# A change to a kernel

A Trainium2 kernel in Tile for eight cores. Each change is traced through the code before it is run; then its result is given, and at the end why.

## The inputs

From the reference program:

~~~python
D_MODEL = 2048
BATCH = 1
SEQ = 512
DEPTH = 1
GRID_W = 64
CTX_LEN = 256
CHUNK = 128
ROWS_PER_CHUNK = CHUNK // GRID_W
MIX_W = D_MODEL
A_WIDTH = MIX_W // 2
A_HEADS = 8
A_HEAD_DIM = A_WIDTH // A_HEADS
B_WIDTH = MIX_W - A_WIDTH
B_HEADS = 4
B_DV = B_WIDTH // B_HEADS
B_DK = B_DV // 2
B_KEY_W = B_HEADS * B_DK
GATE_RANK = 16
GATE_TAU = 16.0
FFN_HIDDEN = -(-8 * D_MODEL // (3 * 256)) * 256
P_IN = 2 * A_WIDTH + 2 * B_KEY_W + 2 * B_WIDTH + 2 * GATE_RANK
EPS = 1e-6
kernel_name = 'hybrid_gmlp_gla_prefix_dit'
_drawn_inputs = setup_float32
def setup_float32(seed: int = 0) -> dict:
    key = jax.random.key(0)
    ks = iter(jax.random.split(key, 32))
    f32 = jnp.float32
    def nrm(shape, scale=1.0):
        return jax.random.normal(next(ks), shape, f32) * scale
    def gain(shape):
        return 1.0 + nrm(shape, 0.05)
    L = DEPTH
    return {
        'x': nrm((BATCH, SEQ, D_MODEL)),
        'c': nrm((BATCH, D_MODEL)),
        'ctx': nrm((BATCH, CTX_LEN, D_MODEL)),
        'c_ctx': nrm((D_MODEL,)),
        'w_mod': nrm((L, D_MODEL, 6 * D_MODEL), 0.5 * D_MODEL ** -0.5),
        'b_mod': nrm((L, 6 * D_MODEL), 0.01),
        'g_pre_mix': gain((L, D_MODEL)),
        'g_post_mix': gain((L, D_MODEL)),
        'g_pre_ffn': gain((L, D_MODEL)),
        'g_post_ffn': gain((L, D_MODEL)),
        'w_in': nrm((L, D_MODEL, P_IN), D_MODEL ** -0.5),
        'gmlp_ln_g': gain((L, A_WIDTH)),
        'gmlp_ln_b': nrm((L, A_WIDTH), 0.01),
        'gmlp_ws': nrm((L, A_HEADS, CHUNK, CHUNK), CHUNK ** -0.5),
        'gmlp_bs': gain((L, A_HEADS, CHUNK)),
        'gla_wd2_fwd': nrm((L, GATE_RANK, B_KEY_W), GATE_RANK ** -0.5),
        'gla_bd_fwd': nrm((L, B_KEY_W), 0.1),
        'gla_wd2_bwd': nrm((L, GATE_RANK, B_KEY_W), GATE_RANK ** -0.5),
        'gla_bd_bwd': nrm((L, B_KEY_W), 0.1),
        'gla_out_g': gain((L, B_WIDTH)),
        'w_out': nrm((L, MIX_W, D_MODEL), MIX_W ** -0.5),
        'w_ffn_in': nrm((L, D_MODEL, 2 * FFN_HIDDEN), D_MODEL ** -0.5),
        'w_ffn_out': nrm((L, FFN_HIDDEN, D_MODEL), FFN_HIDDEN ** -0.5),
    }
def setup_float32(seed=0):
    import zlib
    import numpy as np
    out = dict(_drawn_inputs(seed))
    spreads = {}
    factors = {'ctx': 2.773,
     'c_ctx': 4.233,
     'b_mod': 3.519,
     'g_post_mix': 3.499,
     'g_pre_ffn': 2.853,
     'g_post_ffn': 3.79,
     'gmlp_ln_g': 6.208,
     'gmlp_ln_b': 64.0,
     'gmlp_bs': 6.447,
     'gla_wd2_fwd': 3.473,
     'gla_bd_fwd': 8.0,
     'gla_wd2_bwd': 2.837,
     'gla_bd_bwd': 8.0,
     'gla_out_g': 6.951}
    for name, (base, spread) in spreads.items():
        noise = np.random.default_rng([zlib.crc32(name.encode()), seed]).standard_normal(out[name].shape)
        drawn = base * np.exp(spread * noise) if base else spread * noise
        out[name] = __import__('jax').numpy.asarray(drawn.astype(out[name].dtype))
    for name, factor in factors.items():
        out[name] = (out[name] * factor).astype(out[name].dtype)
    return out
def setup_inputs():
    return {k: jnp.asarray(v).astype(jnp.bfloat16) for k, v in setup_float32(0).items()}
~~~

## The kernel

This version passes the check below. Parts that the changes do not touch are left out, as marked.

~~~python
import contextlib
import numpy as np
import concourse.bass as bass
from concourse import mybir
BF = mybir.dt.bfloat16
F32 = mybir.dt.float32
AF = mybir.ActivationFunctionType
OP = mybir.AluOpType
ORDERED = {mybir.EngineType.Activation, mybir.EngineType.SP, mybir.EngineType.Pool, mybir.EngineType.PE}
RG = [list(range(8))]
D = 2048
KT = 16
EPS = 1e-6
CLAMP = 38.0
HID = 704
WARM = 14
DBG = {}
def input_shard_spec():
    return {"w_ffn_out": (None, None, ("core_a", "core_b", "hbm"))}
def _decay_tables():
    t = np.arange(128)
    tabs = np.zeros((128, 2, 640), np.float32)
    for d in range(2):
        def span(lo, hi):
            return ((t >= lo) & (t < hi)).astype(np.float32)
# ... lines 26 to 65 left out
C_TOT = C_TAB + 1280
C_MF = C_TOT + 2
C_W = C_MF + 256
class Mem:
    def __init__(self, pool):
        self.pool, self.n = pool, 0
    def at(self, off, shape, dt, name):
        return self.pool.tile(list(shape), dt, name=name, tag=name, offset=off)
def kernel(tc, ins, outs):
# ... lines 75 to 85 left out
    with tc.sbuf_pool(name="small", bufs=1) as sm, tc.sbuf_pool(name="big", bufs=1) as bigp, \
            tc.psum_pool(name="psum", bufs=8) as pp, contextlib.ExitStack() as order:
        order.enter_context(tc.manual_schedule(engines=ORDERED))
        def ps(shape, dt=F32):
            return pp.tile(list(shape), dt, name="ps", tag="ps")
        def t(shape, dt, name, bufs=None):
            if bufs:
                return sm.tile(list(shape), dt, name=name, tag=name, bufs=bufs)
            return sm.tile(list(shape), dt, name=name, tag=name)
# ... lines 95 to 124 left out
        W_D, W_K, W_VV, W_V, W_Q = 0, 32, 160, 288, 416
        def ldw(dst0, n, src, parts=1):
            kn = KT // parts
            for p in range(parts):
                dma(out=win[:, kn * p:kn * p + kn, dst0:dst0 + n], in_=wi[0, 128 * kn * p:128 * kn * (p + 1), src].rearrange("(k p) c -> p k c", p=128))
        def ldm(kh, m):
            dma(out=wm1[kh][m][:], in_=wmod[0, 1024 * kh:1024 * kh + 1024, bass.ds(pid * 256 + 2048 * m, 256)].rearrange("(k p) c -> p k c", p=128))
# ... lines 132 to 162 left out
        xres = t([128, 4, 256], BF, "xres")
# ... lines 164 to 179 left out
        for m in range(4):
            if m < 3:
                nc.gpsimd.memset(selm[32 * m:32 * m + 1, m, :], 1.0)
            nc.gpsimd.memset(selm[32 * m:32 * m + 1, 3, :], 1.0)
        def rsqrt(dst, src, n=1):
            nc.gpsimd.tensor_tensor(out=dst, in0=src, in1=half_t[0:src.shape[0], 0:n], op=OP.pow)
        c1 = tc.collective(replica_groups=RG, shared_outs=[modT[:], ssall[:]] + [q[:] for q in xg], sems=6)
        cc = c1.__enter__()
# ... lines 188 to 197 left out
        nc.scalar.activation(rs[:], ms[:], AF.Ln, scale=1.0 / D, bias=eps_t[0:96, :])
        nc.scalar.activation(rs[:], rs[:], AF.Exp, scale=-0.5)
        diag = t([96, 96], BF, "diag")
        nc.vector.tensor_scalar(out=diag[:], in0=ident[0:96, 0:96], scalar1=rs[:], scalar2=None, op0=OP.mult)
        qA = [big.at(R6 + 512 * d, [128, 4, 64], BF, "qA%d" % d) for d in range(2)]
        qB = [big.at(R6 + 1024 + 512 * d, [128, 4, 2, 32], BF, "qB%d" % d) for d in range(2)]
# ... lines 204 to 206 left out
        for d in range(2):
            for z in (kA, kB, kD):
                nc.gpsimd.memset(z[d][:], 0.0)
        pcr = ps([128, 32], BF)
        nc.tensor.transpose(pcr[:], rows[0:32, :], ident[0:32, 0:32])
        cs = t([128, 2, KT], BF, "cs")
        nc.scalar.activation(cs[:].rearrange("p c k -> p (c k)"), pcr[:], AF.Silu)
        lnexp()
        crep = t([128, KT, 32], BF, "crep")
        xch = []
        for q in range(4):
# ... lines 218 to 220 left out
            if q % 2 == 0:
                nc.vector.tensor_copy(xsb[q][:], px[:])
            else:
                nc.scalar.copy(xsb[q][:], px[:])
        def send_x(q):
            inc = cc.remote_dma_broadcast_einops(xg[q][:].rearrange("p r k c -> p r (k c)"), xsb[q][:].rearrange("p k c -> p (k c)"), remote_sem=s_x[q], repeat="R p f -> S p R f")
            cc.wait_inc(s_x[q], inc, acquire=[xg[q][:]])
        send_x(0)
        prb = ps([128, 8], BF)
# ... lines 230 to 239 left out
        b1 = t([128, 2], F32, "b1")
        nc.vector.tensor_scalar(out=b1[:], in0=colb[:, 2:4], scalar1=1.0, scalar2=None, op0=OP.add)
        for h in range(2):
            nc.vector.tensor_scalar(out=msend[:, h, 1, :], in0=pm[0][h][:], scalar1=colb[:, h:h + 1], scalar2=None, op0=OP.add)
            nc.vector.tensor_scalar(out=msend[:, h, 0, :], in0=pm[1][h][:], scalar1=b1[:, h:h + 1], scalar2=colb[:, 4 + h:5 + h], op0=OP.add, op1=OP.mult)
        inc = cc.remote_dma_broadcast_einops(modT[:], msend[:].rearrange("p h s c -> p (h s c)"), remote_sem=s_mod, repeat="R p f -> S p R f")
        cc.wait_inc(s_mod, inc, acquire=[modT[:]])
        def ldk(h):
            nc.gpsimd.memset(win[0:1, 8 * h, W_K:W_K + 1], 0.0)
            dma(out=win[:, 8 * h:8 * h + 8, W_K:W_K + 128], in_=wi[0, 1024 * h:1024 * h + 1024, bass.ds((pid // 2) * 128 + 2560, 128)].rearrange("(k p) c -> p k c", p=128))
        send_x(1)
# ... lines 251 to 267 left out
        dma(out=g3b[:], in_=ins["g_post_ffn"][:, bass.ds(pid * 256, 256)].to_broadcast([128, 256]))
        dma(out=xres[:], in_=xd[0, :, bass.ds(pid * 256, 256)].rearrange("(t p) c -> p t c", p=128))
        for m in range(3):
            dma(out=wm2[:, m, :, :], in_=wmod[0, :, bass.ds(pid * 256 + 2048 * (m + 2), 256)].rearrange("(k p) c -> p k c", p=128))
        dma(out=wout[:], in_=ins["w_out"][0, :, bass.ds(pid * 256, 256)].rearrange("(k p) c -> p k c", p=128))
        nc.gpsimd.tensor_copy(crep[:], cs[:, 0, :].unsqueeze(2).to_broadcast([128, KT, 32]))
        for k in range(KT):
            R, h = k // 2, k % 2
            src = xg[k // 4][:, :, k % 4, :]
            for (c0, c1_, w, s0, s1) in ((0, 256, 1, 64, 96), (256, 768, 0, 0, 64)):
                dst = xT[:, k, c0:c1_].rearrange("p (r c) -> p r c", r=8)
                sc, sh = modT[:, R, 4 * h + w:4 * h + w + 1], modT[:, R, 4 * h + 2 + w:4 * h + 3 + w]
                if w == 0 or k >= 9:
                    nc.vector.tensor_scalar(out=dst, in0=src[:, :, s0:s1], scalar1=sc, scalar2=sh, op0=OP.mult, op1=OP.add)
                else:
                    nc.scalar.activation(dst, src[:, :, s0:s1], AF.Identity, scale=sc, bias=sh)
        GOFF = R5
        E1 = [big.at(GOFF + 4096 * d, [128, 4, 4, 128], BF, "E1%d" % d) for d in range(2)]
# ... lines 286 to 293 left out
        Sb = [big.at(GOFF + 25600 + 1024 * d, [128, 4, 128], BF, "Sb%d" % d) for d in range(2)]
        Sc = [big.at(GOFF + 24576 + 512 * d, [128, 128], F32, "Sc%d" % d) for d in range(2)]
        EC = big.at(GOFF + 27648, [128, 2, 2, 128], BF, "EC")
        Dc = [big.at(GOFF + 28672 + 2048 * d, [128, 4, 128], F32, "Dc%d" % d) for d in range(2)]
# ... lines 298 to 301 left out
        def proj(w0, c0, c1_):
            p = ps([128, c1_ - c0])
            for k in range(KT):
                mm(p[:], lhsT=win[:, k, w0:w0 + 128], rhs=xT[:, k, c0:c1_], start=(k == 0), stop=(k == KT - 1))
            return p
        pwm = ps([128, 384])
# ... lines 308 to 310 left out
        def dproj(kk):
            for (pd, c0, c1_) in ((pdx, 256, 768), (pdc, 0, 256)):
                for g4 in range(4):
                    k = 4 * kk + g4
                    mm(pd[32 * g4:32 * g4 + 32, :], lhsT=win[:, k, W_D:W_D + 32], rhs=xT[:, k, c0:c1_], start=(kk == 0), stop=(kk == 3), tile_position=(0, 32 * g4))
        def kproj(kk):
            for (pd, c0, c1_) in ((pkc_, 0, 256), (pkx_, 256, 768)):
                for k in range(4 * kk, 4 * kk + 4):
                    mm(pd[:], lhsT=win[:, k, W_K:W_K + 128], rhs=xT[:, k, c0:c1_], start=(k == 0), stop=(k == KT - 1))
        for kk in range(4):
            dproj(kk)
        nc.scalar.copy(dT[:, 0:256], pdc[:])
        nc.vector.tensor_copy(dT[:, 256:768], pdx[:])
        wd2 = t([128, 256], BF, "wd2")
        pwd = ps([128, 256])
        mm(pwd[:], lhsT=cst[0:32, C_REP:C_REP + 128], rhs=wd2s[:], start=True, stop=True)
        nc.scalar.copy(wd2[:], pwd[:])
        kproj(0)
        kproj(1)
        for pr in range(3):
# ... lines 331 to 336 left out
            nc.scalar.activation(az[:], pl[:], AF.Abs)
            nc.scalar.activation(az[:], az[:], AF.Exp, scale=-1.0)
            nc.scalar.activation(az[:], az[:], AF.Ln, bias=1.0)
            nc.vector.scalar_tensor_tensor(out=la[:, 2 * pr:2 * pr + 2, :], in0=pl[:], scalar=0.0, in1=az[:], op0=OP.min, op1=OP.subtract)
# ... lines 341 to 344 left out
        pk = proj(W_Q, 256, 768)
        nc.vector.tensor_scalar(out=qT[:], in0=pk[:], scalar1=128.0 ** -0.5, scalar2=None, op0=OP.mult)
        tot = t([128, 2, 6], F32, "tot")
        kTv = kT[:].rearrange("p (n i) -> p n i", n=6)
# ... lines 349 to 351 left out
        def mul(o, a, b):
            nc.vector.tensor_tensor(out=o, in0=a, in1=b, op=OP.mult)
        def e1(d, n):
            pe = ps([128, 512])
            mm(pe[:], lhsT=la[:, 2 + n, 128 * d:128 * d + 128], rhs=tabs[:, d, 0:512], start=True, stop=True)
            nc.scalar.activation(E1[d][:, n, :, :].rearrange("p g i -> p (g i)"), pe[:], AF.Exp)
        def ed(d):
            pdd = ps([128, 4, 128])
            for n in range(4):
                mm(pdd[:, n, :], lhsT=la[:, 2 + n, 128 * d:128 * d + 128], rhs=tabs[:, d, 512:640], start=True, stop=True)
            nc.vector.tensor_scalar(out=Dc[d][:], in0=pdd[:], scalar1=CLAMP, scalar2=-CLAMP, op0=OP.min, op1=OP.max)
            nc.scalar.activation(EDq[d][:], Dc[d][:], AF.Exp)
            nc.scalar.activation(EDk[d][:], Dc[d][:], AF.Exp, scale=-1.0)
        def vtile(n):
            pv = ps([128, 256])
            c0 = 256 + 128 * n
            for k in range(KT):
                mm(pv[:], lhsT=xT[:, k, c0:c0 + 128], rhs=win[:, k, W_VV:W_VV + 256], start=(k == 0), stop=(k == KT - 1))
            nc.vector.tensor_copy(vv[:, 2 + n, :], pv[:, 0:128])
            nc.scalar.activation(vg[:, n, :], pv[:, 128:256], AF.Gelu_apprx_tanh)
        def muls(d):
            ql, kl = (64, 0) if d == 0 else (0, 64)
            mul(kI[d][:, 2:6, :], kx, E1[d][:, :, 3, :])
            mul(qI[d][:], qx, E1[d][:, :, 2, :])
            mul(qA[d][:], qx[:, :, ql:ql + 64], E1[d][:, :, 0, ql:ql + 64])
            mul(kA[d][:, :, kl:kl + 64], kx[:, :, kl:kl + 64], E1[d][:, :, 0, kl:kl + 64])
            for b in range(2):
                q0 = 64 * b + (32 if d == 0 else 0)
                k0 = 64 * b + (0 if d == 0 else 32)
                mul(qB[d][:, :, b, :], qx[:, :, q0:q0 + 32], E1[d][:, :, 1, q0:q0 + 32])
                mul(kB[d][:, :, b, k0:k0 + 32], kx[:, :, k0:k0 + 32], E1[d][:, :, 1, k0:k0 + 32])
# ... lines 383 to 400 left out
        for n in range(2):
            for k in range(KT):
                mm(pv[:, n, :], lhsT=xT[:, k, 128 * n:128 * n + 128], rhs=win[:, k, W_VV:W_VV + 128], start=(k == 0), stop=(k == KT - 1))
        nc.vector.tensor_copy(vv[:, 0:2, :], pv[:])
        ed(0)
# ... lines 406 to 414 left out
        gsb = t([128, 256], F32, "gsb")
        nc.scalar.copy(gsb[:], pg4[:])
        def trans(d):
            ptr = ps([128, 8, 128], BF)
            need = [0, 1] + ([2, 3, 4] if d == 0 else [3, 4, 5])
            for n in need:
                nc.tensor.transpose(ptr[:, n, :], kI[d][:, n, :], ident)
            lo, hi = need[2], need[4] + 1
            nc.scalar.copy(kIN[d][:, 0:2, :], ptr[:, 0:2, :])
            nc.scalar.copy(kIN[d][:, lo:hi, :], ptr[:, lo:hi, :])
        def states(d):
            pkc = ps([128, 2, 128])
            for n in range(2):
                mm(pkc[:, n, :], lhsT=kIN[d][:, n, :], rhs=vv[:, n, :], start=True, stop=True)
            pkx = ps([128, 4, 128])
            corder = [0, 1] if d == 0 else [1, 0]
            xorder = [0, 1, 2, 3] if d == 0 else [3, 2, 1, 0]
            for n in xorder[0:3]:
                mm(pkx[:, n, :], lhsT=kIN[d][:, 2 + n, :], rhs=vv[:, 2 + n, :], start=True, stop=True)
            nc.vector.tensor_copy(Sc[d][:], pkc[:, corder[0], :])
            nc.vector.scalar_tensor_tensor(out=Sf[d][xorder[0]][:], in0=Sc[d][:], scalar=tot[:, d, corder[1]:corder[1] + 1], in1=pkc[:, corder[1], :], op0=OP.mult, op1=OP.add)
            for ii, n in enumerate(xorder):
                nc.gpsimd.tensor_copy(Sb[d][:, n, :], Sf[d][n][:])
                if ii < 3:
                    nc.vector.scalar_tensor_tensor(out=Sf[d][xorder[ii + 1]][:], in0=Sf[d][n][:], scalar=tot[:, d, 2 + n:3 + n], in1=pkx[:, n, :], op0=OP.mult, op1=OP.add)
        def scores(d):
            psc = ps([128, 4, 128])
            for n in range(4):
                for b in range(4):
                    mm(psc[:, n, 32 * b:32 * b + 32], lhsT=kD[d][:, n, b, :], rhs=qD[d][:, n, 32 * b:32 * b + 32], start=(n == 0 and b == 0), stop=False)
                for b in range(2):
                    q0 = 64 * b + (32 if d == 0 else 0)
                    mm(psc[:, n, q0:q0 + 32], lhsT=kB[d][:, n, b, :], rhs=qB[d][:, n, b, :], start=False, stop=False)
                ql = 64 if d == 0 else 0
                mm(psc[:, n, ql:ql + 64], lhsT=kA[d][:, n, :], rhs=qA[d][:, n, :], start=False, stop=(n == 3))
            msk = cst[:, C_MF + 128 * d:C_MF + 128 * d + 128].unsqueeze(1).to_broadcast([128, 4, 128])
            nc.vector.tensor_tensor(out=scS[d][:], in0=psc[:], in1=msk, op=OP.mult)
        uT = t([128, 4, 128], BF, "uT")
        gh = t([128, 4, 128], BF, "gh")
        G = t([128, 4, 128], F32, "G")
        def ug(n):
            c0 = 256 + 128 * n
            def proj_t(j):
                p = ps([128, 128])
                for k in range(KT):
                    mm(p[:], lhsT=wug[:, k, 128 * j:128 * j + 128], rhs=xT[:, k, c0:c0 + 128], start=(k == 0), stop=(k == KT - 1))
                return p
            p = proj_t(0)
            nc.scalar.activation(uT[:, n, :], p[:], AF.Gelu_apprx_tanh)
            yield
            p = proj_t(1)
            nc.scalar.activation(gh[:, n, :], p[:], AF.Tanh, scale=0.5)
            nc.vector.scalar_tensor_tensor(out=G[:, n, :], in0=gh[:, n, :], scalar=1.0, in1=p[:], op0=OP.add, op1=OP.mult)
            yield
        def steps(g, n=100):
            for _ in range(n):
                if next(g, "end") == "end":
                    return
        order.close()
        order.enter_context(tc.manual_schedule(engines=ORDERED | {mybir.EngineType.DVE}))
        st = t([128, 4, 6], F32, "st")
        def bn(n):
            nc.vector.bn_stats(st[:, n, :], vg[:, n, :])
        vtile(2)
        bn(0)
        bn(1)
        trans(0)
        vtile(3)
        bn(2)
        trans(1)
        wf = ins["w_ffn_in"]
        wfih = [big.at(r, [128, 8, 2 * HID], BF, "wfi%d" % i) for i, r in enumerate((R1, R2))]
        def ldwfi(h, q, part):
            ks = 1024 * h + 512 * q
            for (o, n, so) in (((0, 352, 0), (768, 352, 8 * HID)) if part == 0 else
                               ((352, 352, 352), (1120, 288, 8 * HID + 352), (704, 64, 8 * HID + 640))):
                dma(out=wfih[h][:, 4 * q:4 * q + 4, o:o + n], in_=wf[0, ks:ks + 512, bass.ds(pid * HID + so, n)].rearrange("(k p) c -> p k c", p=128))
        def gated_ldwfi(h, q, part):
            nc.gpsimd.memset(wfih[h][0:1, 4 * q:4 * q + 4, 352 * part:352 * part + 1], 0.0)
            ldwfi(h, q, part)
        ldwfi(0, 0, 0)
        ldwfi(0, 1, 0)
        pw = ps([128, 128], BF)
        nc.tensor.transpose(pw[:], ws[:], ident)
        wsT = t([128, 128], BF, "wsT")
        wsum = t([1, 128], BF, "wsum")
        nc.vector.tensor_copy(wsT[:], pw[:])
        states(0)
        pws = ps([1, 128])
        mm(pws[:], lhsT=ones[:, 0:1], rhs=wsT[:], start=True, stop=True)
        nc.vector.tensor_copy(wsum[:], pws[:])
        scores(0)
        bn(3)
        states(1)
        scores(1)
        pb = ps([128, 128])
        mm(pb[:], lhsT=lbrow[:], rhs=wsum[:], start=True, stop=False)
        mm(pb[:], lhsT=ones[0:1, :], rhs=bs[:], start=False, stop=True)
        bsb = t([128, 128], F32, "bsb")
        nc.scalar.copy(bsb[:], pb[:])
        mv = t([128, 4, 2], F32, "mv")
        for n in range(4):
            nc.vector.bn_aggr(mv[:, n, :], st[:, n, :])
        vr = t([128, 4], F32, "vr")
        nc.vector.tensor_scalar(out=vr[:], in0=mv[:, :, 1], scalar1=EPS, scalar2=None, op0=OP.add)
        vr2 = t([128, 4], F32, "vr2")
        rsqrt(vr2[:], vr[:], 4)
        vn = t([128, 4, 128], BF, "vn")
        for n in range(4):
            nc.vector.tensor_scalar(out=vn[:, n, :], in0=vg[:, n, :], scalar1=mv[:, n, 0:1], scalar2=vr2[:, n:n + 1], op0=OP.subtract, op1=OP.mult)
        steps(ug(0))
        lnexp()
        po = ps([128, 4, 128])
        for n in range(4):
            for d in range(2):
                mm(po[:, n, :], lhsT=vv[:, 2 + n, :], rhs=scS[d][:, n, :], start=(d == 0), stop=False)
            for d in range(2):
                mm(po[:, n, :], lhsT=Sb[d][:, n, :], rhs=qI[d][:, n, :], start=False, stop=(d == 1))
        sq = big.at(GOFF, [128, 512], BF, "sq")
        nc.scalar.activation(sq[:], po[:].rearrange("p n i -> p (n i)"), AF.Square)
        pm2 = ps([128, 256])
        mm(pm2[0:96, :], lhsT=cst[0:5, C_E5:C_E5 + 96], rhs=b2r[:], start=True, stop=False)
        def mod2(lo, hi):
            for k in range(lo, hi):
                for m in range(3):
                    mm(pm2[32 * m:32 * m + 32, :], lhsT=crep[:, k, :], rhs=wm2[:, m, k, :], start=False, stop=(k == KT - 1), tile_position=(0, 32 * m))
        mod2(0, 6)
        pss = ps([128, 512])
        mm(pss[:], lhsT=ones, rhs=sq[:], start=True, stop=True)
        ssm = big.at(GOFF + 6144, [1, 512], BF, "ssm")
        nc.scalar.copy(ssm[:], pss[0:1, :])
        inc = cc.remote_dma_broadcast_einops(ssall[:], ssm[:], remote_sem=s_ss, repeat="R p f -> S (R p) f")
        cc.wait_inc(s_ss, inc, acquire=[ssall[:]])
        gated_ldwfi(1, 0, 0)
        ldwfi(1, 1, 0)
        pa = ps([128, 4, 128])
        for n in range(4):
            mm(pa[:, n, :], lhsT=vn[:, n, :], rhs=wsT[:], start=True, stop=True)
        a1 = vg
        nc.vector.scalar_tensor_tensor(out=a1[:], in0=pa[:], scalar=colb[:, 7:8], in1=bsb[:].unsqueeze(1).to_broadcast([128, 4, 128]), op0=OP.mult, op1=OP.add)
        mod2(6, KT)
        mrow = t([128, 256], F32, "mrow")
        nc.vector.tensor_tensor(out=mrow[0:96, :], in0=pm2[0:96, :], in1=gsb[0:96, :], op=OP.mult)
        nc.vector.tensor_copy(mhl[0][0:96, :], mrow[0:96, :])
        nc.vector.tensor_tensor(out=mhl[1][0:96, :], in0=mrow[0:96, :], in1=mhl[0][0:96, :], op=OP.subtract)
        P1, S2, A2, P3 = [mpar[:, m, :] for m in range(4)]
        oR = big.at(GOFF + 1024, [128, 4, 128], F32, "oR")
        outgh = t([128, 1], F32, "outgh")
        nc.vector.tensor_scalar(out=outgh[:], in0=colb[:, 6:7], scalar1=0.5, scalar2=None, op0=OP.mult)
        psr = ps([128, 512])
        mm(psr[:], lhsT=psel[:], rhs=ssall[:], start=True, stop=True)
        rb = big.at(GOFF + 3072, [128, 512], F32, "rb")
        ab = t([128, 4, 2, 128], BF, "ab")
        def gate(n):
            nc.vector.tensor_tensor(out=ab[:, n, 0, :], in0=a1[:, n, :], in1=uT[:, n, :], op=OP.mult)
            nc.vector.tensor_tensor(out=ab[:, n, 1, :], in0=oR[:, n, :], in1=G[:, n, :], op=OP.mult)
        for (lo, hi) in ((0, 1), (1, 4)):
            r = rb[:, 128 * lo:128 * hi]
            nc.scalar.activation(r, psr[:, 128 * lo:128 * hi], AF.Ln, scale=1.0 / 256.0, bias=eps_t[:])
            nc.scalar.activation(r, r, AF.Exp, scale=-0.5)
            nc.vector.scalar_tensor_tensor(out=oR[:, lo:hi, :].rearrange("p n i -> p (n i)"), in0=po[:, lo:hi, :].rearrange("p n i -> p (n i)"), scalar=outgh[:], in1=r, op0=OP.mult, op1=OP.mult)
            if lo == 0:
                gate(0)
        nc.scalar.preload_act_table(AF.Gelu_apprx_tanh)
        steps(ug(1))
        for h in range(2):
            pmb = ps([128, 2, 256])
            for m in range(2 - h):
                for i in range(2):
                    mm(pmb[:, m, :], lhsT=selm[:, 2 * h + m, :], rhs=mhl[i][:], start=(i == 0), stop=(i == 1))
            nc.scalar.copy(mpar[:, 2 * h:2 * h + 2 - h, :], pmb[:, 0:2 - h, :])
        yall = [big.at(R4 + 4096 * i, [128, 8, 2, 128], BF, "yall%d" % i) for i in range(4)]
        hall = [big.at(R4 + 16384 + 4096 * i, [128, 8, 2, 128], BF, "hall%d" % i) for i in range(4)]
        x1 = big.at(R6, [128, 4, 256], F32, "x1")
        N0 = R6 + 4096
        ws_ = [big.at(N0 + 1024 * i, [128, 256], F32, "w%d" % i) for i in range(2)]
        h1s = [big.at(N0 + 2048 + 1024 * i, [128, 256], F32, "h1%d" % i) for i in range(2)]
        hbs = [big.at(N0 + 4096 + 512 * i, [128, 256], BF, "hb%d" % i) for i in range(2)]
        hss = [big.at(N0 + 5120 + 512 * i, [128, 256], BF, "hs%d" % i) for i in range(2)]
        sls = [big.at(N0 + 6144 + 512 * i, [128, 128], F32, "sl%d" % i) for i in range(3)]
        sums = t([128, 4, 4], F32, "sums")
        sg = t([128, 4, 8, 4], F32, "sg")
        s3 = t([128, 4], F32, "s3")
        sg3 = t([128, 4, 8], F32, "sg3")
        for tt in range(4):
            nc.scalar.activation(t([128, 256], BF, "nj", bufs=2)[:], xres[:, tt, :], AF.Square, accum_out=sums[:, tt, 3:4])
        def send_y(tt, cc, sem):
            inc = cc.remote_dma_broadcast_einops(yall[tt][:].rearrange("p r s c -> p r (s c)"), ab[:, tt, :, :].rearrange("p s c -> p (s c)"), remote_sem=sem, repeat="R p f -> S p R f")
            cc.wait_inc(sem, inc, acquire=[yall[tt][:]])
        def y_chain(tt, cc, sem_s, sem_h):
            py = ps([128, 256])
            for k in range(KT):
                mm(py[:], lhsT=yall[tt][:, k % 8, k // 8, :], rhs=wout[:, k, :], start=(k == 0), stop=(k == KT - 1))
            yield
            w = ws_[tt % 2]
            nc.vector.tensor_tensor(out=w[:], in0=py[:], in1=P1, op=OP.mult)
            j = t([128, 256], BF, "nj", bufs=2)
            nc.scalar.activation(j[:], py[:], AF.Square, accum_out=sums[:, tt, 0:1])
            j = t([128, 256], BF, "nj", bufs=2)
            nc.scalar.activation(j[:], w[:], AF.Square, accum_out=sums[:, tt, 1:2])
            j = t([128, 256], BF, "nk", bufs=1)
            nc.vector.tensor_tensor_reduce(out=j[:], in0=w[:], in1=xres[:, tt, :], scale=2.0, scalar=0.0, op0=OP.mult, op1=OP.add, accum_out=sums[:, tt, 2:3])
            inc = cc.remote_dma_broadcast_einops(sg[:, tt, :, :], sums[:, tt, :], remote_sem=sem_s, repeat="R p f -> S p R f")
            cc.wait_inc(sem_s, inc, acquire=[sg[:, tt, :, :]])
            yield
            sr = t([128, 4], F32, "sr", bufs=2)
            nc.vector.tensor_reduce(out=sr[:], in_=sg[:, tt, :, :].rearrange("p r f -> p f r"), axis=mybir.AxisListType.X, op=OP.add)
            q = t([128, 4], F32, "q", bufs=2)
            r1, r2 = t([128, 1], F32, "r1", bufs=2), t([128, 1], F32, "r2", bufs=2)
            nc.vector.tensor_scalar(out=q[:, 0:1], in0=sr[:, 0:1], scalar1=1.0 / D, scalar2=EPS, op0=OP.mult, op1=OP.add)
            rsqrt(r1[:], q[:, 0:1])
            nc.vector.scalar_tensor_tensor(out=q[:, 1:2], in0=sr[:, 1:2], scalar=r1[:], in1=sr[:, 2:3], op0=OP.mult, op1=OP.add)
            nc.vector.scalar_tensor_tensor(out=q[:, 2:3], in0=q[:, 1:2], scalar=r1[:], in1=sr[:, 3:4], op0=OP.mult, op1=OP.add)
            nc.vector.tensor_scalar(out=q[:, 3:4], in0=q[:, 2:3], scalar1=1.0 / D, scalar2=EPS, op0=OP.mult, op1=OP.add)
            rsqrt(r2[:], q[:, 3:4])
            nc.vector.scalar_tensor_tensor(out=x1[:, tt, :], in0=w[:], scalar=r1[:], in1=xres[:, tt, :], op0=OP.mult, op1=OP.add)
            yield
            h1 = h1s[tt % 2]
            nc.vector.scalar_tensor_tensor(out=h1[:], in0=x1[:, tt, :], scalar=r2[:], in1=A2, op0=OP.mult, op1=OP.mult)
            hb = hbs[tt % 2]
            nc.vector.tensor_tensor(out=hb[:], in0=h1[:], in1=S2, op=OP.add)
            yield
            ph = ps([128, 256], BF)
            for h in range(2):
                nc.tensor.transpose(ph[:, 128 * h:128 * h + 128], hb[:, 128 * h:128 * h + 128], ident)
            hs = hss[tt % 2]
            nc.scalar.copy(hs[:], ph[:])
            inc = cc.remote_dma_broadcast_einops(hall[tt][:].rearrange("p r h c -> p r (h c)"), hs[:], remote_sem=sem_h, repeat="R p f -> S p R f")
            cc.wait_inc(sem_h, inc, acquire=[hall[tt][:]])
            yield
        wfo = big.at(R3, [128, 44, 256], BF, "wfo")
        hida = [big.at((R5 + 11264 * i) if i < 3 else R4, [128, 44, 128], BF, "hida%d" % i) for i in range(4)]
        hown = [big.at(R5 + 33792 + 1536 * i, [128, 6, 128], BF, "hown%d" % i) for i in range(4)]
        ofin = [big.at((R7, R7 + 4096, R6 + 11776, R4 + 11264)[i], [128, 8, 256], BF, "ofin%d" % i) for i in range(4)]
        def ffn_in_tile(tt):
            def hmul(pq, off):
                for k in range(KT):
                    mm(pq, lhsT=wfih[k // 8][:, k % 8, off:off + 128], rhs=hall[tt][:, k // 2, k % 2, :], start=(k == 0), stop=(k == KT - 1))
            for i in range(5):
                pab = ps([128, 2, 128])
                hmul(pab[:, 0, :], 128 * i)
                yield
                hmul(pab[:, 1, :], HID + 64 + 128 * i)
                sl = sls[i % 3]
                nc.scalar.activation(sl[:], pab[:, 0, :], AF.Silu)
                nc.vector.tensor_tensor(out=hown[tt][:, i, :], in0=sl[:], in1=pab[:, 1, :], op=OP.mult)
                yield
            pab = ps([128, 128])
            hmul(pab[:], 640)
            sl = sls[2]
            nc.scalar.activation(sl[64:128, :], pab[0:64, :], AF.Silu)
            nc.vector.tensor_tensor(out=hown[tt][64:128, 5, :], in0=sl[64:128, :], in1=pab[64:128, :], op=OP.mult)
            yield
        def send_hid(tt, cc, sem):
            inc = cc.remote_dma_broadcast_einops(hida[tt][:, 0:40, :].rearrange("p (r i) c -> p r (i c)", r=8), hown[tt][:, 0:5, :].rearrange("p i c -> p (i c)"), remote_sem=sem, repeat="R p f -> S p R f")
            for j in range(4):
                inc += cc.remote_dma_broadcast_einops(hida[tt][:, 40 + j, :], hown[tt][64 + 16 * j:80 + 16 * j, 5, :], remote_sem=sem, repeat="R p f -> S (R p) f")
            cc.wait_inc(sem, inc, acquire=[hida[tt][:]])
        c1.__exit__(None, None, None)
        with tc.collective(replica_groups=RG, shared_outs=[sg[:]] + [r[:] for r in yall] + [h[:] for h in hall], sems=12) as cc:
            s_y, s_s, s_h = cc.sems[0:4], cc.sems[4:8], cc.sems[8:12]
            C = [y_chain(tt, cc, s_s[tt], s_h[tt]) for tt in range(4)]
            F = [ffn_in_tile(tt) for tt in range(4)]
            u2, u3 = ug(2), ug(3)
            A, B, Q, H, T = (lambda tt: next(C[tt]),) * 5
            send_y(0, cc, s_y[0])
            gate(1)
            send_y(1, cc, s_y[1])
            gated_ldwfi(0, 0, 1)
            steps(u2)
            gate(2)
            send_y(2, cc, s_y[2])
            A(0)
            B(0)
            gated_ldwfi(0, 1, 1)
            steps(u3)
            gate(3)
            send_y(3, cc, s_y[3])
            nc.scalar.preload_act_table(AF.Silu)
            A(1)
            Q(0)
            B(1)
            gated_ldwfi(1, 0, 1)
            H(0)
            A(2)
            T(0)
            gated_ldwfi(1, 1, 1)
            B(2)
            A(3)
            Q(1)
            H(1)
            B(3)
            T(1)
            Q(2)
            H(2)
            steps(F[0], 2)
            T(2)
            Q(3)
            H(3)
            steps(F[0], 2)
            T(3)
            wm3 = big.at(R7, [128, KT, 256], BF, "wm3")
            nc.gpsimd.memset(wm3[0:1, 0, 0:1], 0.0)
            dma(out=wm3[:], in_=wmod[0, :, bass.ds(pid * 256 + 2048 * 5, 256)].rearrange("(k p) c -> p k c", p=128))
            nc.gpsimd.memset(wfo[0:1, :, 0:1], 0.0)
            wfv = ins["w_ffn_out"][0].rearrange("(r h) c -> r h c", r=8)
            for r in range(8):
                dma(out=wfo[:, 5 * r:5 * r + 5, :], in_=wfv[r, 0:640, :].rearrange("(i p) c -> p i c", p=128))
            for j in range(4):
                for r in range(8):
                    dma(out=wfo[16 * r:16 * r + 16, 40 + j, :], in_=wfv[r, 640 + 16 * j:656 + 16 * j, :])
            steps(F[0])
            steps(F[1], 2)
            pm3 = ps([128, 256])
            for k in range(KT):
                m = k % 4
                if k == 0:
# ... lines 732 to 734 left out
            nc.vector.tensor_tensor(out=mhl[1][:], in0=pm3[:], in1=mhl[0][:], op=OP.subtract)
            steps(F[1], 3)
            pmb = ps([128, 256])
            for i in range(2):
                mm(pmb[:], lhsT=selm[:, 3, :], rhs=mhl[i][:], start=(i == 0), stop=(i == 1))
            nc.vector.tensor_tensor(out=P3, in0=pmb[:], in1=g3b[:], op=OP.mult)
            steps(F[1])
        w3s = [big.at(N0 + 1024 * i, [128, 256], F32, "w3%d" % i) for i in range(2)]
        obs = [big.at(N0 + 2048 + 512 * i, [128, 256], BF, "ob%d" % i) for i in range(4)]
        def f_chain(tt, cc, sem_s, sem_o):
            po = ps([128, 256])
            for k in range(44):
                mm(po[:], lhsT=hida[tt][:, k, :], rhs=wfo[:, k, :], start=(k == 0), stop=(k == 43))
            yield
            j = t([128, 256], BF, "nj", bufs=2)
            nc.scalar.activation(j[:], po[:], AF.Square, accum_out=s3[:, tt:tt + 1])
            w = w3s[tt % 2]
            nc.vector.tensor_tensor(out=w[:], in0=po[:], in1=P3, op=OP.mult)
            inc = cc.remote_dma_broadcast_einops(sg3[:, tt, :].unsqueeze(2), s3[:, tt:tt + 1], remote_sem=sem_s, repeat="R p f -> S p R f")
            cc.wait_inc(sem_s, inc, acquire=[sg3[:, tt, :]])
            yield
            r3 = t([128, 1], F32, "r3", bufs=2)
            nc.vector.tensor_reduce(out=r3[:], in_=sg3[:, tt, :], axis=mybir.AxisListType.X, op=OP.add)
            nc.scalar.activation(r3[:], r3[:], AF.Ln, scale=1.0 / D, bias=eps_t[:])
            nc.scalar.activation(r3[:], r3[:], AF.Exp, scale=-0.5)
            ob = obs[tt]
            nc.vector.scalar_tensor_tensor(out=ob[:], in0=w[:], scalar=r3[:], in1=x1[:, tt, :], op0=OP.mult, op1=OP.add)
            inc = cc.remote_dma_broadcast_einops(ofin[tt][:], ob[:], remote_sem=sem_o, repeat="R p f -> S p R f")
            cc.wait_inc(sem_o, inc, acquire=[ofin[tt][:]])
            yield
            dma(out=out[0, 128 * tt:128 * tt + 128, :], in_=ofin[tt][:].rearrange("p r c -> p (r c)"))
            yield
        with tc.collective(replica_groups=RG, shared_outs=[sg3[:]] + [h[:] for h in hida] + [o[:] for o in ofin], sems=12) as cc:
            s_i, s_3, s_o = cc.sems[0:4], cc.sems[4:8], cc.sems[8:12]
            send_hid(0, cc, s_i[0])
            send_hid(1, cc, s_i[1])
            for tt in range(2, 4):
                steps(F[tt])
                send_hid(tt, cc, s_i[tt])
            lnexp()
            O = [f_chain(tt, cc, s_3[tt], s_o[tt]) for tt in range(4)]
# ... lines 776 to 780 left out
~~~

## The check

Each version is built for the chip and then run in the instruction-level simulator with its race detector on. The run must end, and the outputs must be finite and agree with the reference within bounds. A version can fail by a data race, a semaphore race, a deadlock, NaN or inf, wrong values, a read of memory that it has not written, or a refusal by the build. The simulator fills memory that was never written with NaN and refuses most reads of bytes that still belong to an earlier tile. Tile gives a tile its slot at its first write; tiles of one tag take their slots in the order in which the code first writes them, while other ready work may be reordered; a deadlock over slots is found when the kernel is built. The race detector takes semaphore waits and drains, with what follows from them, as order. Queue order serves between TensorE's matmuls and transposes, except in the row-tile case below; on another engine it does not order a compute instruction's write after an earlier compute instruction's read, whatever the distance. It also counts as data races, when nothing orders them, two engines on one PSUM bank and 32-partition quadrant, reads included; two matmuls from different row tiles of one tiling mode into one bank and quadrant; and two Pool instructions in which different Q7 cores both read or both write the same 16 partitions, the cores being counted from each operand's start partition. A wait on an engine's compute instruction covers its earlier compute instructions. Most reads of SBUF or PSUM bytes last written under another tensor's name are refused, padding included.

## Change 1, to the kernel above

~~~diff
--- before.py
+++ after.py
@@ -431,7 +431,7 @@
             xorder = [0, 1, 2, 3] if d == 0 else [3, 2, 1, 0]
             for n in xorder[0:3]:
                 mm(pkx[:, n, :], lhsT=kIN[d][:, 2 + n, :], rhs=vv[:, 2 + n, :], start=True, stop=True)
-            nc.vector.tensor_copy(Sc[d][:], pkc[:, corder[0], :])
+            nc.scalar.copy(Sc[d][:], pkc[:, corder[0], :])
             nc.vector.scalar_tensor_tensor(out=Sf[d][xorder[0]][:], in0=Sc[d][:], scalar=tot[:, d, corder[1]:corder[1] + 1], in1=pkc[:, corder[1], :], op0=OP.mult, op1=OP.add)
             for ii, n in enumerate(xorder):
                 nc.gpsimd.tensor_copy(Sb[d][:, n, :], Sf[d][n][:])
@@ -486,14 +486,17 @@
         wfih = [big.at(r, [128, 8, 2 * HID], BF, "wfi%d" % i) for i, r in enumerate((R1, R2))]
         def ldwfi(h, q, part):
             ks = 1024 * h + 512 * q
-            for (o, n, so) in (((0, 352, 0), (768, 352, 8 * HID)) if part == 0 else
-                               ((352, 352, 352), (1120, 288, 8 * HID + 352), (704, 64, 8 * HID + 640))):
+            for (o, n, so) in (((0, 352, 0),), ((768, 352, 8 * HID),),
+                               ((352, 352, 352),), ((1120, 288, 8 * HID + 352), (704, 64, 8 * HID + 640)))[part]:
                 dma(out=wfih[h][:, 4 * q:4 * q + 4, o:o + n], in_=wf[0, ks:ks + 512, bass.ds(pid * HID + so, n)].rearrange("(k p) c -> p k c", p=128))
-        def gated_ldwfi(h, q, part):
-            nc.gpsimd.memset(wfih[h][0:1, 4 * q:4 * q + 4, 352 * part:352 * part + 1], 0.0)
-            ldwfi(h, q, part)
-        ldwfi(0, 0, 0)
-        ldwfi(0, 1, 0)
+        def gated_ldwfi(*pieces):
+            h, q, part = pieces[0]
+            o = (0, 768, 352, 1120)[part]
+            nc.gpsimd.memset(wfih[h][0:1, 4 * q:4 * q + 4, o:o + 1], 0.0)
+            for p in pieces:
+                ldwfi(*p)
+        for p in ((0, 0, 0), (0, 0, 1), (0, 1, 0), (0, 1, 1), (1, 0, 0)):
+            ldwfi(*p)
         pw = ps([128, 128], BF)
         nc.tensor.transpose(pw[:], ws[:], ident)
         wsT = t([128, 128], BF, "wsT")
@@ -502,16 +505,19 @@
         states(0)
         pws = ps([1, 128])
         mm(pws[:], lhsT=ones[:, 0:1], rhs=wsT[:], start=True, stop=True)
-        nc.vector.tensor_copy(wsum[:], pws[:])
+        nc.scalar.copy(wsum[:], pws[:])
         scores(0)
-        bn(3)
         states(1)
         scores(1)
+        bn(3)
         pb = ps([128, 128])
         mm(pb[:], lhsT=lbrow[:], rhs=wsum[:], start=True, stop=False)
         mm(pb[:], lhsT=ones[0:1, :], rhs=bs[:], start=False, stop=True)
         bsb = t([128, 128], F32, "bsb")
         nc.scalar.copy(bsb[:], pb[:])
+        sums = t([128, 4, 4], F32, "sums")
+        for tt in range(4):
+            nc.scalar.activation(t([128, 256], BF, "nj", bufs=2)[:], xres[:, tt, :], AF.Square, scale=D ** -0.5, accum_out=sums[:, tt, 3:4])
         mv = t([128, 4, 2], F32, "mv")
         for n in range(4):
             nc.vector.bn_aggr(mv[:, n, :], st[:, n, :])
@@ -525,7 +531,7 @@
         steps(ug(0))
         lnexp()
         po = ps([128, 4, 128])
-        for n in range(4):
+        for n in (3, 2, 1, 0):
             for d in range(2):
                 mm(po[:, n, :], lhsT=vv[:, 2 + n, :], rhs=scS[d][:, n, :], start=(d == 0), stop=False)
             for d in range(2):
@@ -538,21 +544,20 @@
             for k in range(lo, hi):
                 for m in range(3):
                     mm(pm2[32 * m:32 * m + 32, :], lhsT=crep[:, k, :], rhs=wm2[:, m, k, :], start=False, stop=(k == KT - 1), tile_position=(0, 32 * m))
-        mod2(0, 6)
+        mod2(0, 3)
         pss = ps([128, 512])
         mm(pss[:], lhsT=ones, rhs=sq[:], start=True, stop=True)
         ssm = big.at(GOFF + 6144, [1, 512], BF, "ssm")
         nc.scalar.copy(ssm[:], pss[0:1, :])
         inc = cc.remote_dma_broadcast_einops(ssall[:], ssm[:], remote_sem=s_ss, repeat="R p f -> S (R p) f")
         cc.wait_inc(s_ss, inc, acquire=[ssall[:]])
-        gated_ldwfi(1, 0, 0)
-        ldwfi(1, 1, 0)
+        gated_ldwfi((1, 0, 1), (1, 1, 0))
         pa = ps([128, 4, 128])
         for n in range(4):
             mm(pa[:, n, :], lhsT=vn[:, n, :], rhs=wsT[:], start=True, stop=True)
         a1 = vg
         nc.vector.scalar_tensor_tensor(out=a1[:], in0=pa[:], scalar=colb[:, 7:8], in1=bsb[:].unsqueeze(1).to_broadcast([128, 4, 128]), op0=OP.mult, op1=OP.add)
-        mod2(6, KT)
+        mod2(3, KT)
         mrow = t([128, 256], F32, "mrow")
         nc.vector.tensor_tensor(out=mrow[0:96, :], in0=pm2[0:96, :], in1=gsb[0:96, :], op=OP.mult)
         nc.vector.tensor_copy(mhl[0][0:96, :], mrow[0:96, :])
@@ -592,12 +597,9 @@
         hbs = [big.at(N0 + 4096 + 512 * i, [128, 256], BF, "hb%d" % i) for i in range(2)]
         hss = [big.at(N0 + 5120 + 512 * i, [128, 256], BF, "hs%d" % i) for i in range(2)]
         sls = [big.at(N0 + 6144 + 512 * i, [128, 128], F32, "sl%d" % i) for i in range(3)]
-        sums = t([128, 4, 4], F32, "sums")
         sg = t([128, 4, 8, 4], F32, "sg")
         s3 = t([128, 4], F32, "s3")
         sg3 = t([128, 4, 8], F32, "sg3")
-        for tt in range(4):
-            nc.scalar.activation(t([128, 256], BF, "nj", bufs=2)[:], xres[:, tt, :], AF.Square, accum_out=sums[:, tt, 3:4])
         def send_y(tt, cc, sem):
             inc = cc.remote_dma_broadcast_einops(yall[tt][:].rearrange("p r s c -> p r (s c)"), ab[:, tt, :, :].rearrange("p s c -> p (s c)"), remote_sem=sem, repeat="R p f -> S p R f")
             cc.wait_inc(sem, inc, acquire=[yall[tt][:]])
@@ -609,24 +611,23 @@
             w = ws_[tt % 2]
             nc.vector.tensor_tensor(out=w[:], in0=py[:], in1=P1, op=OP.mult)
             j = t([128, 256], BF, "nj", bufs=2)
-            nc.scalar.activation(j[:], py[:], AF.Square, accum_out=sums[:, tt, 0:1])
+            nc.scalar.activation(j[:], py[:], AF.Square, scale=D ** -0.5, accum_out=sums[:, tt, 0:1])
             j = t([128, 256], BF, "nj", bufs=2)
-            nc.scalar.activation(j[:], w[:], AF.Square, accum_out=sums[:, tt, 1:2])
+            nc.scalar.activation(j[:], w[:], AF.Square, scale=D ** -0.5, accum_out=sums[:, tt, 1:2])
             j = t([128, 256], BF, "nk", bufs=1)
-            nc.vector.tensor_tensor_reduce(out=j[:], in0=w[:], in1=xres[:, tt, :], scale=2.0, scalar=0.0, op0=OP.mult, op1=OP.add, accum_out=sums[:, tt, 2:3])
+            nc.vector.tensor_tensor_reduce(out=j[:], in0=w[:], in1=xres[:, tt, :], scale=2.0 / D, scalar=0.0, op0=OP.mult, op1=OP.add, accum_out=sums[:, tt, 2:3])
             inc = cc.remote_dma_broadcast_einops(sg[:, tt, :, :], sums[:, tt, :], remote_sem=sem_s, repeat="R p f -> S p R f")
             cc.wait_inc(sem_s, inc, acquire=[sg[:, tt, :, :]])
             yield
             sr = t([128, 4], F32, "sr", bufs=2)
             nc.vector.tensor_reduce(out=sr[:], in_=sg[:, tt, :, :].rearrange("p r f -> p f r"), axis=mybir.AxisListType.X, op=OP.add)
-            q = t([128, 4], F32, "q", bufs=2)
+            q = t([128, 2], F32, "q", bufs=2)
             r1, r2 = t([128, 1], F32, "r1", bufs=2), t([128, 1], F32, "r2", bufs=2)
-            nc.vector.tensor_scalar(out=q[:, 0:1], in0=sr[:, 0:1], scalar1=1.0 / D, scalar2=EPS, op0=OP.mult, op1=OP.add)
-            rsqrt(r1[:], q[:, 0:1])
-            nc.vector.scalar_tensor_tensor(out=q[:, 1:2], in0=sr[:, 1:2], scalar=r1[:], in1=sr[:, 2:3], op0=OP.mult, op1=OP.add)
-            nc.vector.scalar_tensor_tensor(out=q[:, 2:3], in0=q[:, 1:2], scalar=r1[:], in1=sr[:, 3:4], op0=OP.mult, op1=OP.add)
-            nc.vector.tensor_scalar(out=q[:, 3:4], in0=q[:, 2:3], scalar1=1.0 / D, scalar2=EPS, op0=OP.mult, op1=OP.add)
-            rsqrt(r2[:], q[:, 3:4])
+            gp = nc.gpsimd
+            gp.tensor_scalar(out=r1[:], in0=sr[:, 0:1], scalar1=EPS, scalar2=-0.5, op0=OP.add, op1=OP.pow)
+            gp.tensor_scalar(out=q[:, 0:1], in0=sr[:, 1:2], scalar1=r1[:], scalar2=sr[:, 2:3], op0=OP.mult, op1=OP.add)
+            gp.tensor_scalar(out=q[:, 1:2], in0=q[:, 0:1], scalar1=r1[:], scalar2=sr[:, 3:4], op0=OP.mult, op1=OP.add)
+            gp.tensor_scalar(out=r2[:], in0=q[:, 1:2], scalar1=EPS, scalar2=-0.5, op0=OP.add, op1=OP.pow)
             nc.vector.scalar_tensor_tensor(out=x1[:, tt, :], in0=w[:], scalar=r1[:], in1=xres[:, tt, :], op0=OP.mult, op1=OP.add)
             yield
             h1 = h1s[tt % 2]
@@ -678,38 +679,40 @@
             u2, u3 = ug(2), ug(3)
             A, B, Q, H, T = (lambda tt: next(C[tt]),) * 5
             send_y(0, cc, s_y[0])
+            gated_ldwfi((1, 1, 1))
             gate(1)
             send_y(1, cc, s_y[1])
-            gated_ldwfi(0, 0, 1)
             steps(u2)
             gate(2)
             send_y(2, cc, s_y[2])
+            gated_ldwfi((0, 0, 2), (0, 0, 3))
             A(0)
             B(0)
-            gated_ldwfi(0, 1, 1)
             steps(u3)
             gate(3)
             send_y(3, cc, s_y[3])
+            gated_ldwfi((0, 1, 2), (0, 1, 3))
             nc.scalar.preload_act_table(AF.Silu)
             A(1)
             Q(0)
             B(1)
-            gated_ldwfi(1, 0, 1)
             H(0)
             A(2)
             T(0)
-            gated_ldwfi(1, 1, 1)
+            gated_ldwfi((1, 0, 2), (1, 0, 3))
             B(2)
             A(3)
             Q(1)
             H(1)
             B(3)
+            gated_ldwfi((1, 1, 2), (1, 1, 3))
+            Q(2)
+            steps(F[0], 2)
             T(1)
-            Q(2)
             H(2)
+            Q(3)
             steps(F[0], 2)
             T(2)
-            Q(3)
             H(3)
             steps(F[0], 2)
             T(3)
~~~

### Trace

1. Hunks in order.
 - `states`: the `Sc[d]` copy moves from DVE to ACT (reads bank `pkc`).
 - `ldwfi`/`gated_ldwfi`: parts go from two to four, with `wfih` at R1 and R2. Five ungated loads, one of them into `wfih[1]`.
 - `wsum` copy moves to ACT; `bn(3)` goes behind `scores(1)`; `sums` and the four `xres` squares (tag `nj`) come earlier, with `scale=D ** -0.5`.
 - `po` loop reversed; `mod2` split at 3 instead of 6; a gate with two pieces.
 - `y_chain`: scales by 1/D; `q` becomes [128, 2]; four Pool `tensor_scalar` replace the DVE and Pool mix.
 - Second collective: gates moved, `Q`, `T` and `F[0]` reordered, one more `steps(F[0], 2)`.

2. Coverage of `wfih`. The tuple of tuples is indexed by `[part]`: columns 0–351, 768–1119, 352–703, and 1120–1407 with 704–767. Together that is 0–1407, and 2·HID = 1408. Calls: ungated (0,0,0), (0,0,1), (0,1,0), (0,1,1), (1,0,0); then (1,0,1), (1,1,0); (1,1,1); (0,0,2), (0,0,3); (0,1,2), (0,1,3); (1,0,2), (1,0,3); (1,1,2), (1,1,3). Sixteen distinct triples, so every column of every half and quarter is written once. Source offsets: 8·HID + 0 + 352 meets 8·HID + 352, and 352 + 288 = 640 meets 640 + 64 = 704. The column mapping is that of the earlier version.

3. Gate bytes. `o = (0, 768, 352, 1120)[part]` lies inside the first piece's first DMA in each call: (1,0,1) gives 768, (1,1,1) gives 768, (0,0,2) gives 352. The memset's zero is overwritten by that DMA, a write after write in code order that Tile tracks. `gated_ldwfi((1, 1, 1))` passes one tuple, so `pieces[0]` unpacks. The second piece touches other columns or another quarter, so it needs no order against the memset. No zero survives.

4. Does the earlier `ldwfi(1, 0, 0)` write R2 while an old tile there is still read? The first write of `wfih[1]` moves from behind the `ssm` broadcast to behind `trans(1)`. What held R2 is in lines left out. Of the tiles read after the old place, `xT` and the `wug` weights, read by `ug(1)` to `ug(3)`, could not be there. `win` has its last printed read in `vtile(3)`, ahead of the new place. `Sc`, `Sb` and `E1` sit from GOFF = R5, `qA` and `qB` at R6. What remains is read by `states`, `scores`, `po` and `mod2`: the placement of `kD`, `kB`, `kIN`, `vv` and `wm2` is unseen. Nothing printed puts them in R2; this stays a residual risk.

5. ACT copy in `states`. `nc.scalar.copy(Sc[d][:], pkc[:, corder[0], :])` reads fp32 PSUM and writes fp32 SBUF, both legal for ScalarE. DVE then reads `Sc` and `pkc[:, corder[1], :]`, the same bank. Could ACT and DVE be on that bank together? The DVE `scalar_tensor_tensor` takes `in0=Sc[d]`, which the ACT copy produces, so a semaphore wait separates them. It also has only one PSUM tensor, as the Trainium skill's PSUM page demands. ACT queue: `trans` copies, `Sc` copy for d = 0, `wsum` copy, `Sc` copy for d = 1. Each needs only PE work already ahead, and PE needs `kIN` from the earlier ACT copies. No cycle.

6. `wsum` and `bn(3)`. `pws` is read only by the ACT copy; `pb` then reads `wsum`. `bn(3)` reads `vg[:, 3]`, produced by `vtile(3)`, and `bn_aggr` comes later on DVE. PSUM tiles from `pw`: `pw`, `pkc`, `pkx`, `pws`, `psc`, `pkc`, `pkx`, `psc`, with `pb` ninth. `pw` is freed by the `wsT` copy at the front of that DVE run, so eight slots suffice.

7. `po` reversed. Each n runs four matmuls with `start` on d = 0 only. n = 3 finishes before n = 2 starts, so the bits cleared for the bank belong to finished groups and the data stays. Operands `Sb[d][:, n, :]` are all written before in code. `sq` reads the whole bank afterwards. For `mod2`, k 0–2 and 3–15 make the same sixteen terms, with `stop` at 15; the opening `start` matmul on rows 0–95 is untouched, and interleaved `pss` and `pa` have their own slots.

8. `sums`. The square now yields Σ(x·D^-0.5)² = Σx²/D in column 3; columns 0 and 1 likewise, and column 2 has 2/D. `xres` was loaded well before. Two `nj` slots cycle on one ACT queue; nothing reads them. Before the broadcast of `sums[:, tt, :]`, all four columns are written under that name.

9. Pool chain. `r1 = (sr0 + EPS)^-0.5`; `q0 = sr1·r1 + sr2`; `q1 = q0·r1 + sr3`; `r2 = (q1 + EPS)^-0.5`. Old: `sr1·r1 + sr2`, then ·`r1` + `sr3`, then ·1/D + EPS. With the 1/D already in, both agree. Is the form legal? All operands are fp32 SBUF, the pointer scalars [128, 1] share a dtype, and Pool already ran `OP.pow` in `rsqrt`. The Trainium skill does not say whether Pool's `tensor_scalar` takes pow with an immediate, so a small build risk stays. Same-engine reads of `r1` and `q` start at partition 0, so each Q7 core reads its own 16 partitions, and Tile adds the semaphores.

10. Stage order. tt=1: A, B, Q, H, then T behind the new `F[0]` steps; tt=2: A, B, Q, H, T; tt=3: A, B, Q, H, T. Each generator gets five `next` calls in order. Two-slot reuse: `ws_[0]` written by B(2) after Q(0), `ws_[1]` by B(3) after Q(1). `hbs[0]`: H(2) after T(0); `hbs[1]`: H(3) after T(1). `r2`: Q(2) reuses Q(0)'s slot, last read in H(0); Q(3) reuses Q(1)'s, read in H(1), already issued. All closed.

11. First `steps(F[0], 2)` before T(1). i = 0 reads columns 0–127 and 768–895, parts 0 and 1, all loaded by `gated_ldwfi((1, 1, 1))`. i = 2, now also ahead of T(3), reads 256–383 of part 2, whose last load (1,1,2) is issued before Q(2). `hall[0]` comes from T(0), earlier on every core, and `cc.wait_inc(sem_h...)` with `acquire` precedes the reads. Can T(1)'s `hs` copy, behind the Silu on ACT, close a ring between cores? The Silu needs T(0) of the other cores, and nothing ahead of T(0) needs T(1). No ring. The semaphores and increments per tile are unchanged.

12. Weighing. No certain fault was found. The riskiest new access is the early DMA (1,0,0) into R2; the printed side of it closes with `win`'s last read in `vtile(3)`, and an unseen occupant would show as a build deadlock. Pool's pow form comes second. A pass is forecast.

Verdict before the run: it passes the check (chance of passing: 77 in 100).

### Result

The version was refused by the build.

~~~text
AssertionError: tensor_scalar on nc.gpsimd: op0=add and op1=pow must each be one of bypass, add, subtract, mult, max, min, is_equal, is_gt, is_ge, is_le, is_lt, the Pool engine's TENSOR_SCALAR op set (neuron-cc: NCC_IXCG966 "Instruction engine check failed (Pool)"; a bit-vector op pair is a Vector-engine-only form there, NCC_IBIR766). not_equal and the bit-vector ops run on nc.vector.tensor_scalar; divide, pow, mod and abs_max on neither engine's tensor_scalar
~~~

## Trying a fix

The message refuses `op0=add` with `op1=pow` in a Pool `tensor_scalar`: `pow` is outside the listed op set. `change 1` wrote that pair twice in `y_chain`, for `r1` and `r2`; the first stops the build. Step 9 left this form as a small risk, leaning on `rsqrt`, but `rsqrt` runs `OP.pow` in a `tensor_tensor`, which the working kernel already builds. The two lines between use `mult` and `add`, both listed. A repair can supply the same (value + EPS)^-0.5 in two instructions: a Pool `tensor_scalar` that only adds EPS, then `rsqrt`. Moving it to DVE would not help, since the message bars `pow` in either engine's `tensor_scalar`. The intermediate sums need two more columns of `q`. The 1/D scaling stays in the summands.

~~~diff
--- before.py
+++ after.py
@@ -622,11 +622,13 @@
             sr = t([128, 4], F32, "sr", bufs=2)
             nc.vector.tensor_reduce(out=sr[:], in_=sg[:, tt, :, :].rearrange("p r f -> p f r"), axis=mybir.AxisListType.X, op=OP.add)
-            q = t([128, 2], F32, "q", bufs=2)
+            q = t([128, 4], F32, "q", bufs=2)
             r1, r2 = t([128, 1], F32, "r1", bufs=2), t([128, 1], F32, "r2", bufs=2)
             gp = nc.gpsimd
-            gp.tensor_scalar(out=r1[:], in0=sr[:, 0:1], scalar1=EPS, scalar2=-0.5, op0=OP.add, op1=OP.pow)
-            gp.tensor_scalar(out=q[:, 0:1], in0=sr[:, 1:2], scalar1=r1[:], scalar2=sr[:, 2:3], op0=OP.mult, op1=OP.add)
-            gp.tensor_scalar(out=q[:, 1:2], in0=q[:, 0:1], scalar1=r1[:], scalar2=sr[:, 3:4], op0=OP.mult, op1=OP.add)
-            gp.tensor_scalar(out=r2[:], in0=q[:, 1:2], scalar1=EPS, scalar2=-0.5, op0=OP.add, op1=OP.pow)
+            gp.tensor_scalar(out=q[:, 0:1], in0=sr[:, 0:1], scalar1=EPS, scalar2=None, op0=OP.add)
+            rsqrt(r1[:], q[:, 0:1])
+            gp.tensor_scalar(out=q[:, 1:2], in0=sr[:, 1:2], scalar1=r1[:], scalar2=sr[:, 2:3], op0=OP.mult, op1=OP.add)
+            gp.tensor_scalar(out=q[:, 2:3], in0=q[:, 1:2], scalar1=r1[:], scalar2=sr[:, 3:4], op0=OP.mult, op1=OP.add)
+            gp.tensor_scalar(out=q[:, 3:4], in0=q[:, 2:3], scalar1=EPS, scalar2=None, op0=OP.add)
+            rsqrt(r2[:], q[:, 3:4])
             nc.vector.scalar_tensor_tensor(out=x1[:, tt, :], in0=w[:], scalar=r1[:], in1=xres[:, tt, :], op0=OP.mult, op1=OP.add)
             yield
~~~

Both refused pairs are gone: Pool `tensor_scalar` now uses only `add` and `mult`, and `pow` runs in the form that built before. `q` is again [128, 4], as in the passing kernel, so the space is known to fit. Every operand starts at partition 0, so the Q7 cores keep their own partitions. The build stopped before the rest of the change was judged; the early load into `wfih[1]` over a possibly live tile in R2 is the main risk. Chance of passing: 76 in 100.

The patched version passed the check.

The run confirms that taking `pow` out of the Pool `tensor_scalar` clears the refusal, and that `ldwfi(1, 0, 0)` passes the check; the patched version was not run on a chip. The patch cures the fault and keeps the chain on Pool. It gives up the fused form: six Pool instructions instead of four, and `q` four wide. The two EPS additions could also stand on DVE, as in the kernel above.

## Why change 1 failed

The deciding rule comes from the message: an op is admitted per instruction and per engine, and both ops of a Pool `tensor_scalar` must be in that instruction's own set. Before the change, these lines were protected because the power was taken through `rsqrt`, with `half_t` as the exponent tensor, and EPS was added by a separate `nc.vector.tensor_scalar`, so no `tensor_scalar` held a power.

On a chip. The build refuses this version, so no program exists and nothing reaches a chip.

The trace in hindsight. Step 9 reached the deciding line and let it go. "Pool already ran `OP.pow` in `rsqrt`" is no evidence for another instruction. The remaining doubt was rated "a small build risk" and ranked second in step 12, though it decided the case. The clue was printed: `rsqrt` reads its exponent from `half_t` where an immediate would have been shorter, and no `tensor_scalar` in the printed passing code uses a power.

Step 12 ranked the early load `ldwfi(1, 0, 0)` first. The patched version keeps that load and passes, so it was no fault there. The step's "would show as a build deadlock" is also too strong. Tile keeps the first writes of overlapping placed tiles in program order and lets each wait for the last use of the earlier tiles on its bytes. An occupant of R2 that is still read would therefore only hold the load back, and a deadlock needs that last use to depend on work queued behind the load.

Step 11 is inexact: for i = 2 only columns 352–383 of 256–383 are in part 2, the rest being in part 0, and the second product reads columns 1024–1151, which crosses into part 3 at 1120. `gated_ldwfi((1, 1, 2), (1, 1, 3))`, issued before `Q(2)`, covers the last of it, so the conclusion stands.

To carry over. When a change fuses an operation into `tensor_scalar`, check each op against the op set of that instruction on that engine: pow in a Pool `tensor_tensor` does not license pow in `tensor_scalar`, on Pool or on the Vector engine.
